# A change to a kernel

A Trainium2 kernel in Tile. Each change is traced through the code before it is run; then its result is given, and at the end why.

## The inputs

From the reference program:

~~~python
D_MODEL = 1024
BATCH = 1
SEQ = 512
DEPTH = 2
DEC_BATCH = 8
DEC_SEQ = 8
PAST_LEN = 4096
PAGE_SIZE = 128
N_MIXERS = 2
N_A_LAYERS = (DEPTH + 1) // 2
N_B_LAYERS = DEPTH // 2
CONV_WIDTH = 31
POOL_WINDOWS = (2, 4, 8, 16)
POOL_GROUPS = len(POOL_WINDOWS)
POOL_GROUP_DIM = D_MODEL // POOL_GROUPS
POOL_PREFIX = max(POOL_WINDOWS) - 1
N_MEM = 256
N_MEM_HEADS = 4
MEM_HEAD_DIM = D_MODEL // N_MEM_HEADS
D_FF = 2816
FFN_CONV_WIDTH = 3
N_NORMS = 7
RMS_EPS = 1e-6
LN_EPS = 1e-5
kernel_name = 'hybrid_conformer_pool_memxattn_decoder_step'
_drawn_inputs = setup_inputs
def setup_inputs(seed: int = 0) -> dict:
    key = jax.random.key(seed)
    ks = iter(jax.random.split(key, 40))
    def nrm(shape, scale=1.0):
        return jax.random.normal(next(ks), shape, jnp.float32) * scale
    d, f2 = D_MODEL, 2 * D_FF
    return {
        'x_prompt': nrm((BATCH, SEQ, d)),
        'x_sample': nrm((DEC_BATCH, DEC_SEQ, d)),
        'mem_prompt': nrm((BATCH, N_MEM, d)),
        'state_conv': nrm((N_A_LAYERS, DEC_BATCH, CONV_WIDTH - 1, d), 0.5),
        'state_pool': nrm((N_B_LAYERS, DEC_BATCH, POOL_PREFIX, d)),
        'state_ffn': nrm((DEPTH, DEC_BATCH, FFN_CONV_WIDTH - 1, f2)),
        'cache_mem_k': nrm((DEPTH, DEC_BATCH, N_MEM, N_MEM_HEADS, MEM_HEAD_DIM)),
        'cache_mem_v': nrm((DEPTH, DEC_BATCH, N_MEM, N_MEM_HEADS, MEM_HEAD_DIM)),
        'norm_gains': 1.0 + nrm((DEPTH, N_NORMS, d), 0.05),
        'a_w_in': nrm((N_A_LAYERS, d, 2 * d), d ** -0.5),
        'a_b_in': nrm((N_A_LAYERS, 2 * d), 0.02),
        'a_w_dw': nrm((N_A_LAYERS, CONV_WIDTH, d), CONV_WIDTH ** -0.5),
        'a_b_dw': nrm((N_A_LAYERS, d), 0.02),
        'a_ln_g': 1.0 + nrm((N_A_LAYERS, d), 0.05),
        'a_ln_b': nrm((N_A_LAYERS, d), 0.02),
        'a_w_out': nrm((N_A_LAYERS, d, d), d ** -0.5),
        'a_b_out': nrm((N_A_LAYERS, d), 0.02),
        'p_w_group': nrm((N_B_LAYERS, POOL_GROUPS, POOL_GROUP_DIM, POOL_GROUP_DIM), POOL_GROUP_DIM ** -0.5),
        'p_scale': 1.0 + nrm((N_B_LAYERS, d), 0.1),
        'c_w_q': nrm((DEPTH, d, d), d ** -0.5),
        'c_w_kv': nrm((DEPTH, d, 2 * d), d ** -0.5),
        'c_w_o': nrm((DEPTH, d, d), d ** -0.5),
        'f_w_up': nrm((DEPTH, d, f2), d ** -0.5),
        'f_w_dw': nrm((DEPTH, FFN_CONV_WIDTH, f2), FFN_CONV_WIDTH ** -0.5),
        'f_b_dw': nrm((DEPTH, f2), 0.02),
        'f_w_down': nrm((DEPTH, D_FF, d), D_FF ** -0.5),
    }
def setup_inputs(seed=0):
    import zlib
    import numpy as np
    out = dict(_drawn_inputs(seed))
    spreads = {}
    factors = {'a_b_in': 2.672, 'a_ln_b': 3.446, 'f_b_dw': 3.088}
    for name, (base, spread) in spreads.items():
        noise = np.random.default_rng([zlib.crc32(name.encode()), seed]).standard_normal(out[name].shape)
        drawn = base * np.exp(spread * noise) if base else spread * noise
        out[name] = __import__('jax').numpy.asarray(drawn.astype(out[name].dtype))
    for name, factor in factors.items():
        out[name] = (out[name] * factor).astype(out[name].dtype)
    return out
~~~

## The kernel

This version passes the check below. Parts that the changes do not touch are left out, as marked.

~~~python
from collections import deque
from contextlib import ExitStack
import concourse.bass as bass
import concourse.tile as tile
from concourse import mybir
from concourse.masks import make_identity
F32 = mybir.dt.float32
F16 = mybir.dt.float16
AF = mybir.ActivationFunctionType
ALU = mybir.AluOpType
AX = mybir.AxisListType
D = 1024
SEQ = 512
NB = 8
NS = 8
TS = NB * NS
CW = 31
NMEM = 256
NH = 4
DFF = 2816
NFF = DFF // 128
POOLW = (2, 4, 8, 16)
PP = 15
RMS_EPS = 1e-6
LN_EPS = 1e-5
WS = 64.0
IWS = 1.0 / WS
GS = 8.0
PSC = 4096.0
EXT = 594
TAPN = 592
class Rot:
    def __init__(self, items):
        self.items, self.i = items, -1
    def __call__(self):
        self.i = (self.i + 1) % len(self.items)
        return self.items[self.i]
class Step:
    def __init__(self, tc, ctx, ins, outs):
        self.tc, self.nc, self.A, self.O = tc, tc.nc, ins, outs
        nw = 53200
        sb = ctx.enter_context(tc.tile_pool(name="sb", bufs=1))
        ps = ctx.enter_context(tc.tile_pool(name="ps", bufs=1, space=bass.MemoryType.PSUM))
        dr = ctx.enter_context(tc.tile_pool(name="dr", bufs=1, space=bass.MemoryType.DRAM))
        self.M = sb.tile([128, nw], F32, name="mem")
        self.P = ps.tile([128, 4096], F32, name="psum")
        self.KVD = dr.tile([2, 2, 2, 128, D], F32, name="kvd")
        off = 0
        def take(n):
            nonlocal off
            o, off = off, off + n
            return o
        self.X0 = take(5 * D)
        self.HT0 = take(4096 + 512)
        self.G0 = take(12672)
# ... lines 56 to 60 left out
        self.T0 = take(4752)
        self.ID0 = take(128)
        self.PA0 = take(304)
        self.PF0 = take(352)
        self.ST0 = take(704)
# ... lines 66 to 70 left out
        self.after = {}
# ... lines 72 to 74 left out
        self.acc = Rot([0, 2])
# ... lines 76 to 79 left out
    def f(self, off, n, P=128):
        return self.M[:P, off:off + n]
    def h(self, off, n16, P=128):
        return self.M[:P, off:off + n16 // 2].bitcast(F16)
    def bank(self, b, n=512, P=128):
        return self.P[:P, b * 512:b * 512 + n]
    def sc(self, n=1):
        i = self.small()
        if i + n > 88:
            self.small.i = n - 1
            i = 0
        else:
            self.small.i = i + n - 1
        return self.f(self.SM0 + i, n)
    def slot(self, key=None):
        if key and self.lent and key[0] in ("K", "V") and key[2] in self.lent_to:
            return self.lent.pop(0)
        if key and key[0] == "kv" and self.spare:
            return self.spare.popleft()
        assert self.free, "no slot"
        return self.free.popleft()
    def slot_off(self, s):
        if s >= 100:
            return s
        return self.R0 + 2048 * s
    def release(self, s):
        if s < 100:
            self.free.append(s)
        elif s in self.spares:
            self.spare.append(s)
    def mm(self, out, a, b, start, stop):
        self.nc.tensor.matmul(out, a, b, start=start, stop=stop)
    def tr(self, out, in_):
        P = in_.shape[0]
        self.nc.tensor.matmul(out, in_, self.ident[:P, :P], is_transpose=True, start=True, stop=True)
    def cp(self, out, in_, scale=1.0):
        self.nc.scalar.activation(out, in_, AF.Copy, scale=scale)
    def lo(self, out, src, hi, scale=1.0):
        self.nc.vector.scalar_tensor_tensor(out, src, scale, hi, op0=ALU.mult, op1=ALU.subtract)
    def build_units(self):
        A = self.A
        units = []
        def ws(name, w):
            v = w.rearrange("(k p) n -> p k n", p=128)
            def add(tag, c0):
                units.append(((name, tag), [v[:, 0:4, c0:c0 + 256], v[:, 4:8, c0:c0 + 256]], WS, None))
            return add
        def nat(name, w, nk):
            v = w.rearrange("(k p) n -> p k n", p=128)
            for j in range(nk // 2):
                units.append(((name, j), [v[:, 2 * j, :], v[:, 2 * j + 1, :]], WS, None))
        add = ws("in", A["a_w_in"][0])
        def kv(l, n):
            v = A["c_w_kv"][l].rearrange("(k p) n -> p k n", p=128)
            for g in range(2):
                units.append((("kv", l, n, g),
                              [v[:, 4 * g:4 * g + 2, n * 512:n * 512 + 512],
                               v[:, 4 * g + 2:4 * g + 4, n * 512:n * 512 + 512]], *((1.0, "R") if l == 0 else (WS, None))))
# ... lines 138 to 153 left out
            def smp(nm, src, b):
                v = src[l, b].rearrange("(t p) h d -> t p (h d)", p=128)
                units.append(((nm, l, b), [v[0], v[1]], 1.0, "T" if nm == "K" else None))
# ... lines 157 to 192 left out
        key, _, scale, kind = self.units[self.n_cv]
# ... lines 194 to 222 left out
    def ahead(self, n):
        m = n + 1 + self.NRAW
        for u in range((n + 1) // 2, min(m // 2 + 1, len(self.units))):
            key = self.units[u][0]
            if key[0] in ("K", "V") and key[2] == "P" and not self.kv_done[key[1]]:
                return max(0, 2 * u - (n + 1))
        return self.NRAW
    def pump(self, n=1):
        while n > 0 and self.n_cv < len(self.units):
            key = self.units[self.n_cv][0]
            if not self.free and not (key[0] == "kv" and self.spare) and not (self.lent and key[0] in ("K", "V") and key[2] in self.lent_to):
                return
            s = self.slot(key)
            self.have[self.convert_next(self.slot_off(s))] = s
            n -= 1
    def get(self, key):
        while key not in self.have:
            s = self.slot(self.units[self.n_cv][0])
            self.have[self.convert_next(self.slot_off(s))] = s
        return self.slot_off(self.have[key])
    def drop(self, key):
        self.release(self.have.pop(key))
    def gain(self, ap, o=None):
        if o is None:
            o = self.GAIN0 + self.gq() * D
        g = self.f(o, D)
        self.nc.sync.dma_start(g, ap.partition_broadcast(128))
        return g
    def rstd(self, ms, P, eps):
        a, r = self.sc(), self.sc()
        self.nc.gpsimd.tensor_scalar(a[:P], ms, 1.0, eps, op0=ALU.mult, op1=ALU.add)
        self.nc.gpsimd.tensor_tensor(r[:P], a[:P], self.mhalf[:P], op=ALU.pow)
        return r[:P]
    def post_norm(self, src, t, P, scale, g, tmp, add=None):
        x = self.f(self.X0 + t * D, D, P)
        tmp = tmp[:P]
        ms = self.sc()[:P]
        self.nc.scalar.activation(tmp, src, AF.Square, scale=1.0 / 32, accum_out=ms)
        r = self.rstd(ms, P, RMS_EPS * scale * scale)
        self.nc.vector.scalar_tensor_tensor(tmp, src, r, g[:P], op0=ALU.mult, op1=ALU.mult)
        (add or self.nc.vector).tensor_tensor(x, x, tmp, op=ALU.add)
    def pre_norm(self, x, P, g, h0):
        h0 = h0[:P]
        ms = self.sc()[:P]
        self.nc.scalar.activation(h0, x, AF.Square, scale=1.0 / 32, accum_out=ms)
        r = self.rstd(ms, P, RMS_EPS)
        self.nc.vector.scalar_tensor_tensor(h0, x, r, g[:P], op0=ALU.mult, op1=ALU.mult)
    def split_T(self, h0, P, hi, lo):
        for q in range(2):
            t = self.bank(self.trb()).rearrange("p (c m) -> p c m", c=4)
            for j in range(4):
                c = q * 4 + j
                self.tr(t[:, j, :P], h0[:P, c * 128:(c + 1) * 128])
            hh = hi[:, q * 4:q * 4 + 4]
            self.cp(hh, t[:, :, :P])
            self.nc.vector.tensor_tensor(lo[:, q * 4:q * 4 + 4], t[:, :, :P], hh, op=ALU.subtract)
    def split_D(self, src, o, dst):
        hi, lo = self.h(o, 1024), self.h(o + 512, 1024)
        self.cp(hi, src)
        self.nc.vector.tensor_tensor(lo, src, hi, op=ALU.subtract)
        self.nc.sync.dma_start_transpose(out=dst[0], in_=hi)
        self.nc.sync.dma_start_transpose(out=dst[1], in_=lo)
    def HT(self):
        return self.h(self.HT0, 8192).rearrange("p (c s m) -> p c s m", c=8, s=2)
    def HTs(self):
        return self.h(self.HT0 + 4096, 1024).rearrange("p (c s m) -> p c s m", c=8, s=2)
    def ht_views(self, t):
        if t < 4:
            v = self.HT()[:, :, :, t * 128:(t + 1) * 128]
        else:
            v = self.HTs()
        return v[:, :, 0, :], v[:, :, 1, :]
    def ws_prompt(self, out, off, c0, m0=0, m1=512):
        hi = self.h(off, 2048).rearrange("p (k n) -> p k n", k=8)
        lo = self.h(off + 1024, 2048).rearrange("p (k n) -> p k n", k=8)
        H = self.HT()
        o = out[:, m0:m1]
        for k in range(8):
            self.mm(o, hi[:, k, c0:c0 + 128], H[:, k, 0, m0:m1], k == 0, False)
            self.mm(o, hi[:, k, c0:c0 + 128], H[:, k, 1, m0:m1], False, False)
            self.mm(o, lo[:, k, c0:c0 + 128], H[:, k, 0, m0:m1], False, k == 7)
    def ws_sample(self, out, off, c0):
        hi = self.h(off, 2048).rearrange("p (k n) -> p k n", k=8)
        lo = self.h(off + 1024, 2048).rearrange("p (k n) -> p k n", k=8)
        H = self.HTs()
        for k in range(8):
            self.mm(out, hi[:, k, c0:c0 + 128], H[:, k, 0], k == 0, False)
            self.mm(out, hi[:, k, c0:c0 + 128], H[:, k, 1], False, False)
            self.mm(out, lo[:, k, c0:c0 + 128], H[:, k, 0], False, k == 7)
    def ws_both(self, outp, outs, off, c0):
        hi = self.h(off, 2048).rearrange("p (k n) -> p k n", k=8)
        lo = self.h(off + 1024, 2048).rearrange("p (k n) -> p k n", k=8)
        H, S = self.HT(), self.HTs()
# ... lines 316 to 324 left out
    def nat_w(self, off, kk):
        return (self.h(off + kk * 512, 1024), self.h(off + 1024 + kk * 512, 1024))
    def nat_prompt(self, acc, act, woff, nk, hook=None):
# ... lines 328 to 340 left out
    def nat_last(self, acc, act, woff, nk, half):
        for n in range(2):
            c = slice(n * 512, n * 512 + 512)
            for k in range(nk):
                wh, wl = self.nat_w(woff(k // 2), k % 2)
                a = act(k, 0)
                self.mm(acc[:, c], a, wh[:, c], k == 0, False)
                self.mm(acc[:, c], a, wl[:, c], False, False)
                self.mm(acc[:, c], act(k, 1), wh[:, c], False, k == nk - 1)
            half(n)
    def nat_sample(self, acc, act, woff, nk, order=None, hooks=None):
        order = order or list(range(nk))
        for i, k in enumerate(order):
            if hooks and i in hooks:
                hooks[i]()
            wh, wl = self.nat_w(woff(k // 2), k % 2)
            st, en = i == 0, i == nk - 1
            a = act(k)
            for n in range(2):
                self.mm(acc[:, n * 512:n * 512 + 512], a, wh[:, n * 512:n * 512 + 512], st, False)
            for n in range(2):
                self.mm(acc[:, n * 512:n * 512 + 512], a, wl[:, n * 512:n * 512 + 512], False, en)
    def fold(self, acc, tmp, out):
        self.cp(tmp[:64], acc[64:128])
        self.nc.vector.tensor_tensor(out[:64], acc[:64], tmp[:64], op=ALU.add)
    def natural_stage(self, act_p, act_s, woff, nk, chain, fin, tmps, pre=None, post=None,
                      order=None, hooks=None):
        hook = None
        for t in range(4):
            if pre:
                pre(t)
            acc = self.bank(self.acc(), 1024)
            self.nat_prompt(acc, lambda k, s: act_p(t, k, s), woff, nk, hook)
            chain(t, 128, acc)
            hook = (lambda t=t: fin(t))
            if post:
                post(t)
        if pre:
            pre(4)
        acc = self.bank(self.acc(), 1024)
        if hooks:
            hooks = {i: (lambda n=n: hook() if n == "fin3" else n()) for i, n in hooks.items()}
        self.nat_sample(acc, act_s, woff, nk, order, hooks)
        self.fold(acc, tmps[0], tmps[1])
        return hook, (lambda: chain(4, 64, tmps[1][:64])), (lambda: fin(4))
    def q_fin(self, h0, bufs):
        def fin(t):
            hi, lo = self.ht_views(t)
            if t < self.NFD:
                self.split_D(h0, bufs(), (hi, lo))
            else:
                self.split_T(h0, 128 if t < 4 else TS, hi, lo)
        return fin
    def start(self):
        nc, A = self.nc, self.A
# ... lines 396 to 398 left out
        def later(*a):
            todo.append(a)
# ... lines 401 to 424 left out
        def load_x(t):
            nc.sync.dma_start(self.f(self.X0 + t * D, D), A["x_prompt"][0, t * 128:(t + 1) * 128, :])
        for o in self.SORD:
            if o == "g":
# ... lines 429 to 431 left out
            elif o == "4":
                nc.sync.dma_start(self.f(self.X0 + 4 * D, D, TS), A["x_sample"].rearrange("b s d -> (b s) d"))
            else:
                load_x(int(o))
        for a in todo:
            nc.sync.dma_start(*a)
        self.cst = self.slot()
        cso = self.slot_off(self.cst)
        for i in range(2):
            nc.sync.dma_start(self.f(cso + i * D, D)[:120],
                              A["state_conv"][0, i * 4:i * 4 + 4].rearrange("b r d -> (b r) d"))
        self.ident = self.f(self.ID0, 128)
        make_identity(nc, self.ident)
        self.mhalf = self.f(self.SM0 + 88, 1)
        nc.gpsimd.memset(self.mhalf, -0.5)
        self.psc = self.f(self.SM0 + 89, 1)
        nc.gpsimd.memset(self.psc, PSC)
        self.b_in = lambda c: self.f(self.PA0 + c, 1)
        self.b_dw = lambda c: self.f(self.PA0 + 16 + c, 1)
        self.ln_g = lambda c: self.f(self.PA0 + 24 + c, 1)
        self.ln_b = lambda c: self.f(self.PA0 + 32 + c, 1)
        self.w_dw = lambda k, c: self.f(self.PA0 + 40 + k * 8 + c, 1)
        self.w_dw4 = lambda k, c: self.f(self.PA0 + 40 + k * 8 + c, 4)
        self.b_dw4 = lambda c: self.f(self.PA0 + 16 + c, 4)
        h0 = [self.f(self.T0 + i * D, D) for i in range(4)]
        h0.append(self.f(self.ST0, D))
        self.trb = Rot([4, 5, 6, 7])
        def fin(t):
            hi, lo = self.ht_views(t)
            self.split_T(h0[t], 128 if t < 4 else TS, hi, lo)
        for t in range(5):
            P = 128 if t < 4 else TS
            self.pre_norm(self.f(self.X0 + t * D, D, P), P, g0, h0[t])
            fin(t)
        for bl, dst, n in ((blocks, self.PA0, 304), (blocks2, self.PF0, 352)):
            tb = self.bank(self.trb())
            c = 0
            for o, m in bl:
                self.tr(tb[:, c:c + m], self.f(o, 128)[:m])
                c += m
            self.cp(self.f(dst, n), tb[:, :n])
        self.release(st)
    def fw(self, l, k, c):
        return self.f(self.PF0 + l * 176 + k * 44 + c, 1)
    def fb(self, l, c):
        return self.f(self.PF0 + l * 176 + 132 + c, 1)
    def mem_load(self):
        self.ms = self.slot()
        mo = self.slot_off(self.ms)
        for t in range(2):
            self.nc.sync.dma_start(self.f(mo + t * D, D), self.A["mem_prompt"][0, t * 128:(t + 1) * 128, :])
    def mem_turn(self):
        nc = self.nc
        mo = self.slot_off(self.ms)
        self.kvs = self.slot()
        for t in range(2):
            ms, a = self.sc(), self.sc()
            nc.scalar.activation(self.f(self.slot_off(self.kvs) + t * D, D), self.f(mo + t * D, D), AF.Square,
                                 scale=1.0 / 32, accum_out=ms)
            nc.gpsimd.tensor_scalar(a, ms, 1.0, RMS_EPS, op0=ALU.mult, op1=ALU.add)
            nc.gpsimd.tensor_tensor(self.mem_r(0, t), a, self.mhalf, op=ALU.pow)
            nc.gpsimd.tensor_scalar(self.mem_r(1, t), self.mem_r(0, t), IWS, None, op0=ALU.mult)
        s0, s1 = self.slot(), self.slot()
        v0 = self.f(self.slot_off(s0), 2048).rearrange("p (c m) -> p c m", c=8)
        v1 = self.h(self.slot_off(s1), 4096).rearrange("p (c s m) -> p c s m", c=8, s=2)
        self.mts = {0: (s0, v0), 1: (s1, v1)}
        bk = Rot([6, 0, 1])
        for q in range(4):
            tb = self.bank(bk()).rearrange("p (c m) -> p c m", c=2)
# ... lines 501 to 504 left out
            for j in range(2):
                c = 2 * q + j
                self.cp(v0[:, c], tb[:, j], self.f(self.PA0 + 288 + c, 1))
                g = self.f(self.PA0 + 296 + c, 1)
                self.cp(v1[:, c, 0], tb[:, j], g)
                nc.vector.scalar_tensor_tensor(v1[:, c, 1], tb[:, j], g, v1[:, c, 0], op0=ALU.mult,
                                               op1=ALU.subtract)
        self.release(self.ms)
    def mem_r(self, l, t):
        return self.f(self.SM0 + 90 + 2 * l + t, 1)
    def kv_part(self, l, n):
        nc = self.nc
        s, v = self.mts[l]
        o = self.f(self.slot_off(self.kvs) + (n % 2) * 1024, 1024).rearrange("p (t n) -> p t n", t=2)
        for t in range(2):
            acc = self.bank(self.kvb())
            ts = slice(t * 128, t * 128 + 128)
            for k in range(8):
# ... lines 523 to 530 left out
                self.mm(acc, v[:, k, 1, ts], wh, False, k == 7)
            self.cp(o[:, t], acc, self.mem_r(l, t))
        self.drop(("kv", l, n, 0))
        self.drop(("kv", l, n, 1))
        dst = self.O[5 + n // 2][l, 0].rearrange("(t p) h d -> p t (h d)", p=128)
        nc.sync.dma_start(dst[:, :, n % 2 * 512:n % 2 * 512 + 512], o)
        kd = self.KVD[l, n // 2].rearrange("t p n -> p t n")
        nc.sync.dma_start(kd[:, :, n % 2 * 512:n % 2 * 512 + 512], o)
        if n == 3:
            self.kv_done[l] = True
            self.release(s)
            if l == 1:
                self.release(self.kvs)
    LATE = 100
    ASEQ = "P0 S0 P1 S1 S2 T0 P2 S3 T1 S4 P3 V0 S5 T2 S6 S7"
    QP = ((0, 0, 0, 2, 1, 1, 1, 1, 2, 1, 1, 1, 2), (2, 1, 1, 1, 1, 0, 0, 0, 2, 1, 1, 1, 2))
    ES = (1,)
    SORD = "0gw1w234w"
    PB = 2
    QG = ()
    HK = (8, 14, 20)
    KG = ((1, 0), (1, 1), (2, 0), (2, 1), (3, 0), (3, 1))
    KGC = 6
    BLK = ((0, 512),)
    SMA = ()
    SMP = ()
    XA = ()
    XO = ()
    VPOOL = ()
    NFD = 4
    LT = (0, 1)
    SPV = ((0, 1), (2, 3, 4, 5), (6, 7), ())
    VP = 2
    GATE = ()
    TD = ""
    SP = (0,) * 8
    CP = (1,) * 5
    KV_TAIL = 4
    POOL_PROD = ()
    LATE_S = 20
    DK = 4
    S_ACT = 4
    FRESH_DVE = False
    PLAN = {0: (("d", 0),), 1: (("p", 1),), 2: (("d", 2),), 3: (("p", 3),), 4: (("d", 4),), 5: (("p", 5),),
            6: (("d", 6),), 7: (("d", 7), ("x",), ("s",))}
    def conv_module(self, l):
        nc, A = self.nc, self.A
        PE_ = self.f(self.G0, 8 * 606).rearrange("p (c n) -> p c n", c=8)
        SE_ = self.f(self.G0 + 4848, 8 * 304).rearrange("p (c b n) -> p c b n", c=8, b=8)
        CT = self.f(self.G0 + 8576, 4096).rearrange("p (c n) -> p c n", c=8)
        CTs = self.f(self.G0 + 8064, 512).rearrange("p (c n) -> p c n", c=8)
        CMP = PE_[:, :, 542:606]
        nc.gpsimd.memset(PE_[:, :, 0:30], 0.0)
        self.mts = {}
        self.kvb = Rot([0, 1, 2, 3])
        self.trb = Rot([6])
        pbanks = Rot([self.bank(5), self.bank(7)])
        pslot = self.slot()
        po = self.slot_off(pslot)
        prods = Rot([self.f(po + i * 512, 512) for i in range(4)]
                    + [self.f(self.T0 + 3328, 512), self.f(self.T0 + 3840, 512)])
        sprod_at = (self.ST0, self.ST0 + 512, self.T0 + 2304, self.T0 + 2816)
        sprods = Rot([self.f(o, 512) for o in sprod_at])
        def conv_dve(cs):
            bk = [pbanks() for _ in cs]
            for b, c in zip(bk, cs):
                nc.vector.tensor_scalar(b, PE_[:, c, 0:512], self.w_dw(0, c), self.b_dw(c), op0=ALU.mult, op1=ALU.add)
            for k in range(1, CW):
                for b, c in zip(bk, cs):
                    o = b if k < CW - 1 else CT[:, c]
                    nc.vector.scalar_tensor_tensor(o, PE_[:, c, k:k + 512], self.w_dw(k, c), b,
                                                   op0=ALU.mult, op1=ALU.add)
        def conv_pool(c):
            if c in self.POOL_PROD:
                nc.gpsimd.tensor_scalar(CT[:, c], PE_[:, c, 0:512], self.w_dw(0, c), self.b_dw(c),
                                        op0=ALU.mult, op1=ALU.add)
            else:
                nc.scalar.activation(CT[:, c], PE_[:, c, 0:512], AF.Identity, scale=self.w_dw(0, c), bias=self.b_dw(c))
            for k in range(1, CW):
                pr = prods()
                if c in self.POOL_PROD:
                    nc.gpsimd.tensor_scalar(pr, PE_[:, c, k:k + 512], self.w_dw(k, c), 1.0, op0=ALU.mult, op1=ALU.mult)
                else:
                    self.cp(pr, PE_[:, c, k:k + 512], self.w_dw(k, c))
                nc.gpsimd.tensor_tensor(CT[:, c], CT[:, c], pr, op=ALU.add)
        sv = CTs.rearrange("p c (b s) -> p c b s", b=8)
        def w8(k, n):
            return self.f(self.PA0 + 40 + k * 8, 8).unsqueeze(2).unsqueeze(3).to_broadcast([128, 8, 8, n])
        def prefix_s(ks):
            for o in sprod_at:
                nc.gpsimd.tensor_copy(self.f(o, 1), CT[:, 7, 511:512])
            for k in ks:
                n = min(8, 30 - k)
                pr = sprods().rearrange("p (c b s) -> p c b s", c=8, b=8)[:, :, :, :n]
                a = self.S_ACT
                nc.vector.tensor_tensor(pr[:, a:], SE_[:, a:, :, k:k + n], w8(k, n)[:, a:], op=ALU.mult)
                for c in range(a):
                    self.cp(pr[:, c], SE_[:, c, :, k:k + n], self.w_dw(k, c))
                if k == 0:
                    b = self.f(self.PA0 + 16, 8).unsqueeze(2).unsqueeze(3).to_broadcast([128, 8, 8, 8])
                    nc.gpsimd.tensor_tensor(sv, pr, b, op=ALU.add)
                else:
                    nc.gpsimd.tensor_tensor(sv[:, :, :, :n], sv[:, :, :, :n], pr, op=ALU.add)
        def fresh_s():
            e = nc.vector if self.FRESH_DVE else nc.gpsimd
            for k in range(CW - 8, CW):
                n = 30 - k
                pr = sprods().rearrange("p (c b s) -> p c b s", c=8, b=8)[:, :, :, n:]
                e.tensor_tensor(pr, SE_[:, :, :, 30:30 + 8 - n], w8(k, 8 - n), op=ALU.mult)
                e.tensor_tensor(sv[:, :, :, n:], sv[:, :, :, n:], pr, op=ALU.add)
        KIND = {"d": lambda *c: conv_dve(c), "p": conv_pool, "s": fresh_s, "x": lambda: prefix_s(range(CW - 1))}
        def pair(p):
            j, c0 = p // 2, (p % 2) * 128
            acc = self.bank(2 * (p % self.PB), 1024)
            sm = self.bank(4)[:, (p % 2) * 128:(p % 2) * 128 + 128]
            og = self.get(("in", ("g", j)))
            if p == 0:
                for m0, m1 in self.BLK:
                    self.ws_prompt(acc[:, 512:1024], og, c0, m0, m1)
                self.ws_sample(sm[:, 64:128], og, c0)
            else:
                self.ws_both(acc[:, 512:1024], sm[:, 64:128], og, c0)
            oa = self.get(("in", ("a", j)))
            self.ws_both(acc[:, 0:512], sm[:, 0:64], oa, c0)
            if p % 2:
                self.drop(("in", ("a", j)))
                self.drop(("in", ("g", j)))
            ua = self.f(self.T0 + (p % 2) * 1152, 576)
            sg = self.f(self.T0 + (p % 2) * 1152 + 576, 576)
            nc.scalar.activation(sg[:, 0:512], acc[:, 512:1024], AF.Sigmoid, scale=IWS, bias=self.b_in(8 + p))
            nc.scalar.activation(ua[:, 0:512], acc[:, 0:512], AF.Identity, scale=IWS, bias=self.b_in(p))
            nc.scalar.activation(sg[:, 512:576], sm[:, 64:128], AF.Sigmoid, scale=IWS, bias=self.b_in(8 + p))
            nc.scalar.activation(ua[:, 512:576], sm[:, 0:64], AF.Identity, scale=IWS, bias=self.b_in(p))
            nc.vector.tensor_tensor(PE_[:, p, 30:606], ua, sg, op=ALU.mult)
            self.cp(SE_[:, p, :, 30:38], CMP[:, p].rearrange("p (b s) -> p b s", b=8))
            with self.tc.high_priority(offset=-self.LATE if p < 7 else 0):
                for job in self.PLAN.get(p, ()):
                    KIND[job[0]](*job[1:])
        def state_turn():
            so = self.slot_off(self.cst)
            for i in range(2):
                for q in range(2):
                    t = self.bank(self.trb()).rearrange("p (c m) -> p c m", c=4)
                    for j in range(4):
                        c = q * 4 + j
                        self.tr(t[:, j, :120], self.f(so + i * D + c * 128, 128)[:120])
                    self.cp(SE_[:, q * 4:q * 4 + 4, i * 4:i * 4 + 4, 0:30],
                            t[:, :, :120].rearrange("p c (b r) -> p c b r", b=4))
            self.release(self.cst)
        pair(0)
        self.pump(2)
        state_turn()
        pair(1)
        self.pump(1)
        self.mem_load()
        for p in range(2, 8):
            pair(p)
            if p == 6:
                self.mem_turn()
            self.pump(1 if p < 7 else 2)
        self.spares = (self.HT0, self.HT0 + 2048)
        self.spare.extend(self.spares)
        self.pump(2)
        nslot = self.slot()
        no = self.slot_off(nslot)
        for i, n in ((0, 30), (1, 64)):
            o = self.f(no + i * D, D)
            for q in range(2):
                t = self.bank(self.trb())
                for j in range(4):
                    c = q * 4 + j
                    self.tr(t[:n, j * 128:(j + 1) * 128], PE_[:, c, 512:542] if i == 0 else CMP[:, c])
                self.cp(o[:n, q * 512:(q + 1) * 512], t[:n])
            if i == 0:
                nc.sync.dma_start(self.O[2][0, 0], o[:30])
            else:
                for b in range(NB):
                    nc.sync.dma_start(self.O[7][0, b, 22:30], o[b * 8:b * 8 + 8])
        nc.sync.dma_start(self.O[7][0, :, 0:22], A["state_conv"][0, :, 8:30])
        self.release(nslot)
        parts = deque((a, n) for a in range(2) for n in range(4))
        def kv_pump():
            while self.units[self.n_cv][0][0] == "kv" and (self.spare or self.free):
                self.pump(1)
        def kv_next():
            if parts:
                self.kv_part(*parts.popleft())
                kv_pump()
                for _ in range(2):
                    if self.units[self.n_cv][0][0] == "aout":
                        self.pump(1)
        for _ in range(8 - self.KV_TAIL):
            kv_next()
        self.release(pslot)
        self.smb, self.trb = Rot([4, 5]), Rot([6, 7])
        CS = self.h(self.G0, 8192).rearrange("p (c s m) -> p c s m", c=8, s=2)
        CSs = self.h(self.G0 + 4096, 1024).rearrange("p (c s m) -> p c s m", c=8, s=2)
        n0s = [self.f(self.G0 + 4608 + i * D, D) for i in range(2)]
        bb = self.f(self.G0 + 6656, D)
        s0 = self.f(self.T0, 2 * D)
        tmp, tmp2, h0 = self.f(self.T0 + 2 * D, D), self.f(self.T0 + 3 * D, D), self.f(self.ST0, D)
        def ln_a(t):
            P = 128 if t < 4 else TS
            n0 = n0s[t % 2]
            acc = self.bank(4, 1024)
            for c in range(8):
                self.tr(acc[:P, c * 128:(c + 1) * 128], CT[:, c, t * 128:(t + 1) * 128] if t < 4 else CTs[:, c])
            bs = self.sc(12)[:P]
            mv = self.sc(2)[:P]
            for q in range(2):
                nc.vector.bn_stats(bs[:, q * 6:q * 6 + 6], acc[:P, q * 512:q * 512 + 512])
            nc.vector.bn_aggr(mv, bs)
            r = self.rstd(mv[:, 1:2], P, LN_EPS)
            nmr = self.sc()[:P]
            nc.vector.scalar_tensor_tensor(nmr, mv[:, 0:1], -1.0, r, op0=ALU.mult, op1=ALU.mult)
            nc.scalar.activation(n0[:P], acc[:P], AF.Identity, scale=r, bias=nmr)
        def ln_b(ts):
            n = len(ts)
            P = 128 if ts[0] < 4 else TS
            v = s0.rearrange("p (c m) -> p c m", c=8)[:, :, :n * P]
            dst = CS[:, :, :, ts[0] * 128:ts[0] * 128 + n * 128] if ts[0] < 4 else CSs
            for q in range(4):
                tb = self.bank(self.trb()).rearrange("p (c m) -> p c m", c=2)
                for j in range(2):
                    c = q * 2 + j
                    for i, t in enumerate(ts):
                        self.tr(tb[:, j, i * P:i * P + P], n0s[t % 2][:P, c * 128:(c + 1) * 128])
                    nc.scalar.activation(v[:, c], tb[:, j, :n * P], AF.Silu, scale=self.ln_g(c), bias=self.ln_b(c))
                cs = slice(q * 2, q * 2 + 2)
                self.cp(dst[:, cs, 0, :], v[:, cs], GS)
                self.lo(dst[:, cs, 1, :], v[:, cs], dst[:, cs, 0, :], GS)
        ln_a(0)
        ln_a(1)
        kv_next()
        nc.sync.dma_start(bb, A["a_b_out"][0].partition_broadcast(128))
        gp = self.gain(A["norm_gains"][l, 1])
        gn = self.gain(A["norm_gains"][l, 2])
        ln_b((0, 1))
        kv_next()
        while parts:
            kv_next()
        assert len(self.spare) == 2
        self.spare.clear()
        self.spares = ()
        offs = {j: self.get(("aout", j)) for j in range(4)}
        def chain(t, P, src):
            nc.vector.scalar_tensor_tensor(tmp2[:P], bb[:P], WS * GS, src, op0=ALU.mult, op1=ALU.add)
            self.post_norm(tmp2[:P], t, P, WS * GS, gp, tmp, nc.gpsimd if t in self.XA else None)
            self.pre_norm(self.f(self.X0 + t * D, D, P), P, gn, h0)
        bufs = Rot([self.G0 + 8704 + i * D for i in range(3)])
        def pre(t):
            if t == 0:
                ln_a(2)
                ln_a(3)
            if t == 1:
                ln_b((2, 3))
            if t == 2:
                ln_a(4)
            if t == 3:
                ln_b((4,))
        for j in self.QG:
            self.after[(("q", 0), j)] = CSs[:, 7, 1, 63:64]
        pend = self.natural_stage(lambda t, k, s: CS[:, k, s, t * 128:(t + 1) * 128],
                                  lambda k: CSs[:, k].rearrange("p s m -> p (s m)"),
                                  lambda j: offs[j], 8, chain, self.q_fin(h0, bufs), (tmp, tmp2), pre)
        for j in range(4):
            self.drop(("aout", j))
        self.trb = Rot([6, 7])
        return pend
    def attention(self, l, pend):
        nc, A = self.nc, self.A
        fin3, chain4, fin4 = pend
        QT = self.h(self.G0, 8192).rearrange("p (c s m) -> p c s m", c=8, s=2)
        self.turn_buf = Rot([self.G0 + 4096 + i * D for i in range(4)])
        OT = self.h(self.G0 + 4096, 8192).rearrange("p (c s m) -> p c s m", c=8, s=2)
        QB = self.h(self.G0 + 8192, 8 * 1088)
        def q_eval_p(m, bk):
            hi = QT[:, m, 0]
            self.cp(hi, self.bank(bk), IWS)
            self.lo(QT[:, m, 1], self.bank(bk), hi, IWS)
        def q_eval_s(m, sm):
            v = QB[:, m * 1088:(m + 1) * 1088].rearrange("p (b n) -> p b n", n=136)
            src = sm[:, 0:64].rearrange("p (b s) -> p b s", b=8)
            self.cp(v[:, :, 0:8], src, IWS)
            self.lo(v[:, :, 64:72], src, v[:, :, 0:8], IWS)
        def q_off(m):
            return self.get((("q", l), m // 2)), (m % 2) * 128
        def q_s(m):
            sm = self.bank(self.smb())
            self.ws_sample(sm[:, 0:64], *q_off(m))
            q_eval_s(m, sm)
        QP = self.QP[l]
        early = None
        if l in self.ES:
            early = self.slot()
            late, self.turn_buf = self.turn_buf, Rot([self.slot_off(early) + i * D for i in range(2)])
        for m in range(4):
            self.ws_prompt(self.bank(m), *q_off(m), 0, 384)
# ... lines 829 to 833 left out
        if early is not None:
            self.release(early)
            self.turn_buf = late
        if l in self.GATE:
# ... lines 838 to 844 left out
        for i in range(8):
            nc.gpsimd.memset(self.f(self.G0 + 8192 + i * 544, 544), 0.0)
        self.ffn_state_turn()
        for m in range(4, 8):
# ... lines 849 to 858 left out
        def k_views(off):
            return (self.h(off, 2048).rearrange("p (c m) -> p c m", c=8),
                    self.h(off + 1024, 2048).rearrange("p (c m) -> p c m", c=8))
        ss = self.bank(0, 1024)
        abk = Rot([2])
        self.trb = Rot([6, 7, 4, 5])
        pbuf = [self.f(self.T0, D), self.f(self.T0 + D, D)]
        PT = self.h(self.T0 + 2 * D, 4096).rearrange("p (c s m) -> p c s m", c=8, s=2)
        def softmax(s, p, P, t):
            mx, nb, sm, rc = (self.sc(4)[:P] for _ in range(4))
            nc.vector.tensor_reduce(mx, s.rearrange("p (h m) -> p h m", h=NH), axis=AX.X, op=ALU.max)
            nc.vector.tensor_scalar(nb, mx, -1.0 / 16, None, op0=ALU.mult)
            for h in range(NH):
                nc.scalar.activation(p[:, h * 256:(h + 1) * 256], s[:, h * 256:(h + 1) * 256], AF.Exp,
                                     scale=1.0 / 16, bias=nb[:, h:h + 1], accum_out=sm[:, h:h + 1])
            nc.vector.reciprocal(rc, sm)
            for h in range(NH):
                ph = p[:, h * 256:(h + 1) * 256]
                if t in self.SMP:
                    nc.gpsimd.tensor_scalar(ph, ph, rc[:, h:h + 1], self.psc[:P], op0=ALU.mult, op1=ALU.mult)
                    continue
                if t in self.SMA:
                    if h == 0:
                        nc.vector.tensor_scalar(rc, rc, PSC, None, op0=ALU.mult)
                    self.cp(ph, ph, rc[:, h:h + 1])
                    continue
                nc.vector.tensor_scalar(ph, ph, rc[:, h:h + 1], PSC, op0=ALU.mult, op1=ALU.mult)
        def scores_p(t):
            kh, kl = k_views(self.get(("K", l, "P")))
# ... lines 888 to 898 left out
        def scores_s(b):
            kh, kl = k_views(self.get(("K", l, b)))
            for c in range(8):
                h = c // 2
                o = ss[:, h * 256:(h + 1) * 256]
                q = QB[:, c * 1088 + b * 128:c * 1088 + b * 128 + 128]
                self.mm(o, q, kh[:, c], b == 0 and c % 4 == 0, False)
                self.mm(o, q, kl[:, c], False, b == NB - 1 and c % 4 == 3)
            self.drop(("K", l, b))
        def p_T(t):
            p = pbuf[t % 2]
            r = slice((t % 2) * 128, (t % 2) * 128 + 128)
            if str(t) in self.TD:
                self.split_D(p, self.HT0 + t * D, [PT[:, :, s, r] for s in range(2)])
            else:
                self.split_T(p, 128, PT[:, :, 0, r], PT[:, :, 1, r])
        def pv(pair):
# ... lines 916 to 918 left out
            for h in range(NH):
# ... lines 920 to 929 left out
                hi = OT[:, 2 * h:2 * h + 2, 0, pair * 256:(pair + 1) * 256]
                self.cp(hi, ob, GS / PSC)
                self.lo(OT[:, 2 * h:2 * h + 2, 1, pair * 256:(pair + 1) * 256], ob, hi, GS / PSC)
        for op in self.ASEQ.split():
# ... lines 934 to 960 left out
        def sample_pT():
            tb = self.bank(self.trb()).rearrange("p (c m) -> p c m", c=8)
            for c in range(8):
                self.tr(tb[:, c, :], s_t[:, c * 128:(c + 1) * 128])
            v = tb.rearrange("p c (b m) -> p c b m", b=8)
            for q in range(2):
                cs = slice(q * 4, q * 4 + 4)
                self.cp(PTs[:, cs, :, 0, :], v[:, cs])
                nc.vector.tensor_tensor(PTs[:, cs, :, 1, :], v[:, cs], PTs[:, cs, :, 0, :], op=ALU.subtract)
# ... lines 970 to 992 left out
        def chain(t, P, src):
            self.post_norm(src, t, P, WS * GS, gp, tmp, nc.gpsimd if t in self.XO else None)
            self.pre_norm(self.f(self.X0 + t * D, D, P), P, gn, h0)
            self.pump(self.CP[t])
        def pre(t):
            if t == 1:
                if "V1" not in self.ASEQ:
                    pv(1)
                self.drop(("V", l, "P"))
                sample_pT()
                self.pump(self.VP)
                for b in self.SPV[0]:
                    sample_pv(b)
                    self.pump(1)
                self.lent = []
            elif t > 1:
                for b in self.SPV[t - 1]:
                    sample_pv(b)
                    self.pump(1)
        bufs = Rot([self.G0 + 1024 + i * D for i in range(3)])
        self.acc.i = 0
# ... lines 1014 to 1019 left out
    def ffn_state_load(self, l):
        nc, A = self.nc, self.A
        self.fst = self.slot()
        so = self.slot_off(self.fst)
        v = A["state_ffn"][l].rearrange("b r (c k) -> c (b r) k", k=128)
        for g in range(6):
            n = min(8, 44 - g * 8)
            nc.sync.dma_start(self.f(so + g * 128, 128)[:n * 16], v[g * 8:g * 8 + n])
    def ffn_state_turn(self):
        so = self.slot_off(self.fst)
        for q in range(2):
            t = self.bank(self.trb())
            c = 0
            for g in range(q * 3, q * 3 + 3):
                n = min(8, 44 - g * 8) * 16
                self.tr(t[:, c:c + n], self.f(so + g * 128, 128)[:n])
                c += n
            self.cp(self.f(self.ST0 + q * 384, c), t[:, :c])
        self.release(self.fst)
    def Gp(self):
        return self.h(self.G0, 4 * 22 * 256).rearrange("p (t k s m) -> p t k s m", t=4, k=NFF, s=2)
    def Gs(self):
        return self.h(self.G0 + 4 * 2816, NFF * 128).rearrange("p (k s m) -> p k s m", k=NFF, s=2)
    def ffn(self, l, pend):
        nc, A = self.nc, self.A
# ... lines 1045 to 1052 left out
        def evac_p(p, acc):
            e = ext[p % 2]
            self.cp(e[:, :, 2:514], acc.rearrange("p (g n) -> p g n", g=2), IWS)
        def process(p, sm):
            e, c = ext[p % 2], cb[p % 2]
            es = e[:, :, 514:594].rearrange("p g (b s) -> p g b s", s=10)
# ... lines 1059 to 1107 left out
        def u_off(p, g):
            return self.get((("up", l), (("g", "v")[g], p // 2))), (p % 2) * 128
        def u_drop(p):
            if p % 2:
                for g in "gv":
                    self.drop((("up", l), (g, p // 2)))
        accs = [self.bank(self.acc(), 1024) for _ in range(2)]
        def u_p(p, g, m0=0, m1=512):
            self.ws_prompt(accs[p % 2][:, g * 512:(g + 1) * 512], *u_off(p, g), m0, m1)
        def u_s(p):
            sm = self.bank(self.smb())
            for g in range(2):
                self.ws_sample(sm[:, g * 64:(g + 1) * 64], *u_off(p, g))
            return sm
# ... lines 1122 to 1159 left out
        def woff(j):
            key = (name, j)
            if key in extra:
                return extra[key]
            if key not in self.have and not self.free:
                o = hto.pop(0)
                k = self.convert_next(o)
                extra[k] = o
                assert k == key
                return o
            return self.get(key)
# ... lines 1171 to 1173 left out
        def chain(t, P, src):
            self.post_norm(src, t, P, WS * GS, gp, tmp)
            x = self.f(self.X0 + t * D, D, P)
            if l == 1:
                if t < 4:
                    nc.sync.dma_start(self.O[0][0, t * 128:(t + 1) * 128, :], x)
                else:
                    nc.sync.dma_start(self.O[1].rearrange("b s d -> (b s) d"), x)
            else:
                self.pre_norm(x, P, gn, (h0, h1)[t % 2])
        def fin(t):
            if l == 0:
                self.pool_T(t, (h0, h1)[t % 2], (h1, h0)[t % 2])
# ... lines 1187 to 1205 left out
            def half(n):
                c = slice(n * 512, n * 512 + 512)
                nc.scalar.activation(h0[:, c], acc[:, c], AF.Square, scale=1.0 / 32, accum_out=ms[:, n:n + 1])
# ... lines 1209 to 1227 left out
    def pool_band(self, o):
# ... lines 1229 to 1231 left out
        BS = self.f(o + 1024, 60).rearrange("p (w n) -> p w n", w=4)
        BP = self.f(o + 1084, 256).rearrange("p (w n) -> p w n", w=4)
        BN = self.f(o + 1340, 256).rearrange("p (w n) -> p w n", w=4)
        self.band = (B0, B1, BS, BP, BN)
        def keep(ap, pattern, base, cm):
            nc.gpsimd.affine_select(out=ap, in_=ap, pattern=pattern, compare_op=ALU.is_ge, fill=0.0,
                                    base=base, channel_multiplier=cm)
# ... lines 1239 to 1261 left out
    def pt_views(self, t):
        o = self.G0 + t * 2816
        if t < 4:
            v = self.h(o, 2048).rearrange("p (c s m) -> p c s m", c=8, s=2)
        else:
            v = self.h(o, 1024).rearrange("p (c s m) -> p c s m", c=8, s=2)
        return v
    def pool_T(self, t, h0, hprev):
        nc = self.nc
        B0, B1, BS, BP, BN = self.band
        P = 128 if t < 4 else TS
# ... lines 1273 to 1298 left out
        nc, A = self.nc, self.A
# ... lines 1300 to 1307 left out
        def wlo(g):
            return wl0[:, g] if g < 3 else wl1
# ... lines 1310 to 1348 left out
        def turn(t):
            hi, lo = self.ht_views(t)
            self.split_T(self.f(seg(t, 0), D), 128 if t < 4 else TS, hi, lo)
        self.pool_product, self.pool_turn = product, turn
        def post(t):
            if t == 1:
                weights()
            elif t == 2:
                product(0)
                product(1)
            elif t == 3:
                product(2)
        return post
    def pool_module(self, l, pend):
        fin3, chain4, fin4 = pend
        self.pool_product(3)
        chain4()
        def rest():
            fin4()
            self.pool_product(4)
        return (lambda: self.pool_turn(3)), rest, (lambda: self.pool_turn(4))
    def body(self):
        self.start()
        for l in range(2):
            if l == 0:
                pend = self.conv_module(l)
            else:
                pend = self.pool_module(l, pend)
            pend = self.attention(l, pend)
            pend = self.ffn(l, pend)
def hybrid_step(tc, ins, outs):
    with ExitStack() as ctx:
        if True:
            Step(tc, ctx, ins, outs).body()
_INS = ['x_prompt', 'x_sample', 'mem_prompt', 'state_conv', 'state_pool', 'state_ffn', 'cache_mem_k', 'cache_mem_v',
        'norm_gains', 'a_w_in', 'a_b_in', 'a_w_dw', 'a_b_dw', 'a_ln_g', 'a_ln_b', 'a_w_out', 'a_b_out',
        'p_w_group', 'p_scale', 'c_w_q', 'c_w_kv', 'c_w_o', 'f_w_up', 'f_w_dw', 'f_b_dw', 'f_w_down']
_OUTS = [((1, 512, 1024), 'float32'), ((8, 8, 1024), 'float32'), ((1, 1, 30, 1024), 'float32'),
# ... lines 1387 to 1389 left out
def kernel(**inputs):
# ... lines 1391 to 1397 left out
    for name in _INS:
        a = _np.ascontiguousarray(inputs[name])
        arrays[f"in_{name}_dram"] = a
        ins[name] = nc.dram_tensor(f"in_{name}_dram", a.shape, _mybir.dt.from_np(a.dtype), kind="ExternalInput").ap()
    for i, (shape, dtype) in enumerate(_OUTS):
        dt = _mybir.dt.from_np(_np.dtype(dtype))
        outs.append(nc.dram_tensor(f"out_{i}_dram", shape, dt, kind="ExternalOutput").ap())
# ... lines 1405 to 1409 left out
~~~

## The check

Each version is built for the chip and then run in the instruction-level simulator with its race detector on. The run must end, and the outputs must be finite and agree with the reference within bounds. A version can fail by a data race, a semaphore race, a deadlock, NaN or inf, wrong values, a read of memory that it has not written, or a refusal by the build. The simulator fills memory that was never written with NaN and refuses most reads of bytes that still belong to an earlier tile. Tile gives a tile its slot at its first write; tiles of one tag take their slots in the order in which the code first writes them, while other ready work may be reordered; a deadlock over slots is found when the kernel is built.

## Change 1, to the kernel above

~~~diff
--- before.py
+++ after.py
@@ -571,8 +571,8 @@
     DK = 4
     S_ACT = 4
     FRESH_DVE = False
-    PLAN = {0: (("d", 0),), 1: (("p", 1),), 2: (("d", 2),), 3: (("p", 3),), 4: (("d", 4),), 5: (("p", 5),),
-            6: (("d", 6),), 7: (("d", 7), ("x",), ("s",))}
+    PLAN = {0: (("d", 0),), 1: (("p", 1),), 2: (("d", 2),), 3: (("p", 3),), 4: (("d", 4),), 5: (("d", 5),),
+            6: (("d", 6),), 7: (("e", 7), ("s",))}
     def conv_module(self, l):
         nc, A = self.nc, self.A
         PE_ = self.f(self.G0, 8 * 606).rearrange("p (c n) -> p c n", c=8)
@@ -617,8 +617,6 @@
         def w8(k, n):
             return self.f(self.PA0 + 40 + k * 8, 8).unsqueeze(2).unsqueeze(3).to_broadcast([128, 8, 8, n])
         def prefix_s(ks):
-            for o in sprod_at:
-                nc.gpsimd.tensor_copy(self.f(o, 1), CT[:, 7, 511:512])
             for k in ks:
                 n = min(8, 30 - k)
                 pr = sprods().rearrange("p (c b s) -> p c b s", c=8, b=8)[:, :, :, :n]
@@ -638,11 +636,45 @@
                 pr = sprods().rearrange("p (c b s) -> p c b s", c=8, b=8)[:, :, :, n:]
                 e.tensor_tensor(pr, SE_[:, :, :, 30:30 + 8 - n], w8(k, 8 - n), op=ALU.mult)
                 e.tensor_tensor(sv[:, :, :, n:], sv[:, :, :, n:], pr, op=ALU.add)
-        KIND = {"d": lambda *c: conv_dve(c), "p": conv_pool, "s": fresh_s, "x": lambda: prefix_s(range(CW - 1))}
+        wsp = self.h(self.G0 + 7280, 496).rearrange("p (s k c) -> p s k c", s=2, k=CW)
+        idh = self.h(self.G0 + 7528, 128)
+        wall = self.f(self.PA0 + 40, 248).rearrange("p (k c) -> p k c", k=CW)
+        self.cp(idh, self.ident)
+        self.cp(wsp[:, 0], wall, WS)
+        self.lo(wsp[:, 1], wall, wsp[:, 0], WS)
+        diag = {}
+        def diag_build(c):
+            ds = self.slot()
+            parts = [self.h(self.slot_off(ds), 4096), CT[:, 5:8].rearrange("p c n -> p (c n)").bitcast(F16),
+                     self.h(self.G0 + 7592, 768)]
+            for i, (k0, k1) in enumerate(((0, 16), (16, 28), (28, 31))):
+                v = parts[i][:, :(k1 - k0) * 256].rearrange("p (s k n) -> p s k n", s=2, n=128)
+                for sp in range(2):
+                    for k in range(k0, k1, self.DK):
+                        n = min(self.DK, k1 - k)
+                        nc.gpsimd.tensor_tensor(v[:, sp, k - k0:k - k0 + n], idh.unsqueeze(1).to_broadcast([128, n, 128]),
+                                                wsp[:, sp, k:k + n, c].unsqueeze(2).to_broadcast([128, n, 128]),
+                                                op=ALU.mult)
+                for k in range(k0, k1):
+                    diag[k] = (v[:, 0, k - k0], v[:, 1, k - k0])
+            diag["slot"] = ds
+        def conv_pe(c):
+            xs = self.h(self.T0, 1084).rearrange("p (s n) -> p s n", s=2)
+            self.cp(xs[:, 0], PE_[:, c, 0:542])
+            nc.vector.tensor_tensor(xs[:, 1], PE_[:, c, 0:542], xs[:, 0], op=ALU.subtract)
+            acc = self.bank(0)
+            for k in range(CW):
+                dh, dl = diag[k]
+                self.mm(acc, dh, xs[:, 0, k:k + 512], k == 0, False)
+                self.mm(acc, dh, xs[:, 1, k:k + 512], False, False)
+                self.mm(acc, dl, xs[:, 0, k:k + 512], False, k == CW - 1)
+            nc.scalar.activation(CT[:, c], acc, AF.Identity, scale=IWS, bias=self.b_dw(c))
+            self.release(diag["slot"])
+        KIND = {"d": lambda *c: conv_dve(c), "p": conv_pool, "s": fresh_s, "e": conv_pe, "x": lambda: prefix_s(range(CW - 1))}
         def pair(p):
             j, c0 = p // 2, (p % 2) * 128
             acc = self.bank(2 * (p % self.PB), 1024)
-            sm = self.bank(4)[:, (p % 2) * 128:(p % 2) * 128 + 128]
+            sm = self.bank((4, 6)[p % 2])
             og = self.get(("in", ("g", j)))
             if p == 0:
                 for m0, m1 in self.BLK:
@@ -679,7 +711,10 @@
             self.release(self.cst)
         pair(0)
         self.pump(2)
+        diag_build(7)
         state_turn()
+        with self.tc.high_priority(offset=-self.LATE_S):
+            prefix_s(range(CW - 1))
         pair(1)
         self.pump(1)
         self.mem_load()
@@ -721,12 +756,11 @@
                         self.pump(1)
         for _ in range(8 - self.KV_TAIL):
             kv_next()
-        self.release(pslot)
         self.smb, self.trb = Rot([4, 5]), Rot([6, 7])
         CS = self.h(self.G0, 8192).rearrange("p (c s m) -> p c s m", c=8, s=2)
         CSs = self.h(self.G0 + 4096, 1024).rearrange("p (c s m) -> p c s m", c=8, s=2)
-        n0s = [self.f(self.G0 + 4608 + i * D, D) for i in range(2)]
-        bb = self.f(self.G0 + 6656, D)
+        n0s = [self.f(po + i * D, D) for i in range(2)]
+        bb = self.f(self.G0 + 11648, D)
         s0 = self.f(self.T0, 2 * D)
         tmp, tmp2, h0 = self.f(self.T0 + 2 * D, D), self.f(self.T0 + 3 * D, D), self.f(self.ST0, D)
         def ln_a(t):
@@ -777,7 +811,7 @@
             nc.vector.scalar_tensor_tensor(tmp2[:P], bb[:P], WS * GS, src, op0=ALU.mult, op1=ALU.add)
             self.post_norm(tmp2[:P], t, P, WS * GS, gp, tmp, nc.gpsimd if t in self.XA else None)
             self.pre_norm(self.f(self.X0 + t * D, D, P), P, gn, h0)
-        bufs = Rot([self.G0 + 8704 + i * D for i in range(3)])
+        bufs = Rot([self.G0 + 8576 + i * D for i in range(3)])
         def pre(t):
             if t == 0:
                 ln_a(2)
@@ -788,6 +822,7 @@
                 ln_a(4)
             if t == 3:
                 ln_b((4,))
+                self.release(pslot)
         for j in self.QG:
             self.after[(("q", 0), j)] = CSs[:, 7, 1, 63:64]
         pend = self.natural_stage(lambda t, k, s: CS[:, k, s, t * 128:(t + 1) * 128],
~~~

### Trace

1. The hunks in order.
- `PLAN`: channel block 5 moves from `conv_pool` to `conv_dve`. Block 7 moves from `conv_dve` to a new kind `"e"`, and `"x"` leaves the plan.
- `prefix_s`: loses the four one-column copies from `CT[:, 7, 511:512]` into the `sprod_at` buffers.
- New `wsp`, `idh`, `wall`, `diag_build` and `conv_pe`: these touch G0+7280 to 7976, one slot, `CT[:, 5:8]`, T0, PSUM bank 0 and `CT[:, 7]`.
- `sm`: becomes bank 4 or bank 6 instead of halves of bank 4.
- After pair 0: `diag_build(7)` is added, and `prefix_s` runs after `state_turn`.
- `release(pslot)`: moves to `pre(3)`. `n0s` moves into that slot and `bb` to G0+11648.
- `bufs`: moves from G0+8704 to G0+8576.

2. Do the new G0 regions overlap? `PE_` takes 8*606 = 4848 words. `SE_` takes 8*304 = 2432 and ends at 7280. `wsp` is 496 fp16 = 248 words, to 7528. `idh` is 64 words, to 7592. `parts[2]` is 768 fp16 = 384 words, to 7976. `CTs` starts at 8064 and ends at 8576, where `CT` begins; `CT` ends at 12672. These are disjoint and inside `take(12672)`.

3. Do the diagonals fit? k 0..15 need 16*256 = 4096 fp16, the 2048-word slot exactly. k 16..27 need 12*256 = 3072 fp16, which is 1536 words, exactly `CT[:, 5:8]`. k 28..30 need 768 fp16. All fit. The source `wsp` is written by `self.cp` and `self.lo` from `wall`, which lies in PA0 and was filled in `start`. `idh` comes from `self.ident`. Both are written before `diag_build`.

4. Are the operands legal? The new Pool instructions use SBUF only, which the Trainium skill requires since GpSimd cannot reach PSUM. `conv_pe` multiplies fp16 by fp16 into 512 fp32 columns, one PSUM bank. `xs` has 1084 fp16 = 2*542, and `k:k + 512` reaches at most 30+512 = 542. The 93 matmuls start at k = 0 and stop at k = 30, so the group is well formed.

5. `prefix_s` after pair 0: its reads are `SE_[..., k:k + n]` with k+n at most 30. `state_turn` has filled columns 0..29 of all eight channel blocks and batches before it. At k = 0 it writes all of `sv`; at k = 29, n = 1. The removed copies wrote nothing that another line needs, and the four product buffers are written before use. This closes.

6. Banks: `sm` on bank 6 for odd p shares it with `trb = Rot([6])`. Each use is one group written and then evacuated in program order, and Tile orders accesses to one bank by two engines. `conv_pe` uses bank 0 after pair 7, whose `acc` is banks 2 and 3. No two accumulation groups are left open there.

7. Slots: `diag_build` holds one more slot until `conv_pe`. By hand at p == 6: `pslot`, diag, `ms`, three pumped units, `kvs`, `s0`, `s1`, nine in all. The slot count is in left-out lines, so no refusal can be shown from the print.

8. Does anything write `CT[:, 5:8]` between the build of the diagonals and their use? `diag_build(7)` runs after pair 0. The reads are in `conv_pe(7)`, in the jobs of pair 7. In between, pair 5 runs `("d", 5)`. In `conv_dve`, for k = 1..29 the output is the PSUM bank; at k = 30 `o = b if k < CW - 1 else CT[:, c]` gives `CT[:, 5]`, 512 words written. Pair 6 does the same to `CT[:, 6]`.

9. Which diagonals are lost? `v` is laid out (s, k, n). The hi part of k 16..27 is 12*128 = 1536 fp16 = 768 words: `CT[:, 5]` covers hi k 16..23, and the first half of `CT[:, 6]` covers hi k 24..27. The second half of `CT[:, 6]` is 512 fp16, lo k 16..19. Only lo k 20..27, in `CT[:, 7]`, survive. So `dh` for k = 16..27 is overwritten by convolution results.

10. Can the scheduler save this? `high_priority(offset=-self.LATE ...)` changes priority only; Tile keeps write-after-write and read-after-write in program order. In that order the build comes first, the convolution of blocks 5 and 6 next, the matmuls last. Tile therefore makes `conv_pe` wait for the overwriting values. There is no race, and the corruption is the same on every schedule.

11. What do the matmuls read? Each fp32 result is seen as two fp16 values. The upper halves of ordinary results cannot have an all-ones fp16 exponent. The lower half is sixteen low mantissa bits, in effect random, so about one in 32 has exponent 31, which is inf or NaN. Each output row of `acc` sums 128 partitions over twelve overwritten matrices, half of whose columns are such lower halves. Thousands of inf or NaN weights enter bank 0, and inf with mixed signs or zero gives NaN. The ACTIVATE then writes it to `CT[:, 7]`.

12. Where does it go? `ln_a` transposes all eight blocks and `bn_stats` runs over the token's row, so one bad channel ruins the mean and variance of every prompt token. `prompt` rows then carry NaN into `X0` through `post_norm`.

13. Remaining place, `bb`: G0+11648 is (11648-8576)/512 = block 6, so `bb` covers `CT[:, 6:8]`. Its DMA is written after `ln_a(1)`, while `ln_a(2)` and `ln_a(3)` in `pre(0)` still read these blocks. That is a second certain fault, finite by itself, and later. `bufs` at 8576..11648 is first written by `fin(0)` in tile 1, after those reads. `n0s` in `pslot` lasts until `ln_b((4,))`, before the release.

14. Weighing: both overwrites are certain. The first met is the loss of the diagonals in `CT[:, 5:7]`, which brings non-finite values into the PSUM accumulation of block 7 before layer norm. The forecast is NaN or inf; wrong values would be the next possibility, and a lack of slots is not shown.

Verdict before the run: it produces NaN or inf (chance of passing: 3 in 100).

### Result

The version produced NaN or inf.

~~~text
NonfiniteError: the PE array's copy of I-1651's weights has 222 nan elements, 1.35498046875%
~~~

## Trying a fix

Steps 8 to 11: I-1651 is likely a matmul loading an overwritten `dh` from `CT[:, 5]` or `CT[:, 6]`; its 222 of 16384 elements give 1.35498046875%. Diagonals need words idle until `conv_pe`: three quarters of `pslot`. Step 13's `bb` also returns to G0+6656.

~~~diff
--- before.py
+++ after.py
@@ -588,5 +588,5 @@
         pslot = self.slot()
         po = self.slot_off(pslot)
-        prods = Rot([self.f(po + i * 512, 512) for i in range(4)]
+        prods = Rot([self.f(po + 1536, 512)]
                     + [self.f(self.T0 + 3328, 512), self.f(self.T0 + 3840, 512)])
         sprod_at = (self.ST0, self.ST0 + 512, self.T0 + 2304, self.T0 + 2816)
@@ -646,5 +646,5 @@
         def diag_build(c):
             ds = self.slot()
-            parts = [self.h(self.slot_off(ds), 4096), CT[:, 5:8].rearrange("p c n -> p (c n)").bitcast(F16),
+            parts = [self.h(self.slot_off(ds), 4096), self.h(po, 3072),
                      self.h(self.G0 + 7592, 768)]
             for i, (k0, k1) in enumerate(((0, 16), (16, 28), (28, 31))):
@@ -761,5 +761,5 @@
         CSs = self.h(self.G0 + 4096, 1024).rearrange("p (c s m) -> p c s m", c=8, s=2)
         n0s = [self.f(po + i * D, D) for i in range(2)]
-        bb = self.f(self.G0 + 11648, D)
+        bb = self.f(self.G0 + 6656, D)
         s0 = self.f(self.T0, 2 * D)
         tmp, tmp2, h0 = self.f(self.T0 + 2 * D, D), self.f(self.T0 + 3 * D, D), self.f(self.ST0, D)
~~~

The diagonals take po to po+1536, and the three remaining product buffers lie outside them; `n0s` is written only after `conv_pe`. `bb` ends at G0+7680, over `SE_`, `wsp`, `idh` and spent diagonals, below `CTs` at 8064. Slot counts are unchanged, and that build got as far as the simulator. What remains is a fault that the NaN hid, in the early `prefix_s`, in the shared banks or in left-out lines of `attention`. Chance of passing: 85 in 100.

The patched version passed the check.

The pass confirms that the diagonals and `bb` hold together where they now lie. Simulated only, not run on a chip. It cures the fault and adds no ordering line. It gives up three of the six product buffers of `conv_pool`, so less room for `cp` to run ahead of the Pool adds, and the change's place for `bb`. That move was not run alone, so its need rests on step 13's order. No further place to mend shows in print.

## Why change 1 failed

The rule is from the code: storage lent as scratch must have no other writer until its last reader. Tile keeps conflicting accesses in program order, so it faithfully preserves an overwrite. Before the change nothing was parked in `CT[:, 5:8]` ahead of its last reads in `ln_a`; until then each block there held only its own convolution result. The same rule covers `bb`, which must not land on `CT` blocks still to be read. A chip would be harmed too: the diagonals are lost by program order, so block 7 is wrong.

The trace in hindsight. Step 8 decided it, by finding the writers of `CT[:, 5]` and `CT[:, 6]` between build and use; step 9's map recounts correctly.

Step 11 is false in "twelve overwritten matrices": by step 9's own map it is sixteen, twelve hi and four lo. The run stopped on the weights copy, so the later path through bank 0 and layer norm was not seen.

Step 7's "three pumped units" fits the printed `pump` calls but rests on a unit order in left-out lines. The build runs `assert self.free`, and it had finished before the simulator reported, so no slot was lacking.

Two small slips are harmless. Step 1's "halves of bank 4" were slices of 128 of its 512 columns. Step 6's "one group" is two for `sm`, `sm[:, 64:128]` and then `sm[:, 0:64]`, both finished before they are evacuated.

Step 13's second fault is real in the printed order: `bb` covers `CT[:, 6:8]` before `ln_a(2)` and `ln_a(3)` read it. No run showed its effect. The patched version lacks it, since `bb` now ends at G0+7680, below `CTs` and `CT`. That the first `bufs` write falls in tile 1 leans on the left-out `nat_prompt`; that it follows those reads is printed, since `hook` is `None` in tile 0.

To carry over. When a change puts data in storage that looks idle, check that what lay there has had its last read. Then list every write to that range in program order up to the new data's last read, including results that the same change reassigns.
